# A change to a kernel

A Trainium2 kernel in Tile. Each change is traced through the code before it is run; then its result is given, and at the end why.

## The inputs

From the reference program:

~~~python
D_MODEL = 1024
BATCH = 1
SEQ = 2048
DEPTH = 1
HEAD_DIM = D_MODEL // 16
ATTN_HEADS = 6
ATTN_WIDTH = ATTN_HEADS * HEAD_DIM
ATTN_PATTERNS = ((128, 1), (512, 4), (2048, 16))
HEADS_PER_PATTERN = ATTN_HEADS // len(ATTN_PATTERNS)
CONV_GROUPS = 4
CONV_WIDTH = CONV_GROUPS * HEAD_DIM
CONV_TAPS = 31
LRU_HEADS = 6
LRU_WIDTH = LRU_HEADS * HEAD_DIM
LRU_CONV_TAPS = 4
LRU_C = 8.0
MIX_WIDTH = ATTN_WIDTH + CONV_WIDTH + LRU_WIDTH
D_FF = 4 * D_MODEL
RMS_EPS = 1e-6
LN_EPS = 1e-5
Q0 = 0
K0 = Q0 + ATTN_WIDTH
V0 = K0 + ATTN_WIDTH
CA0 = V0 + ATTN_WIDTH
CG0 = CA0 + CONV_WIDTH
LG0 = CG0 + CONV_WIDTH
LX0 = LG0 + LRU_WIDTH
IN_COLS = LX0 + LRU_WIDTH
kernel_name = "hymba_style_conv_dilattn_rglru_block"
_drawn_inputs = setup_inputs
def setup_inputs(seed: int = 0) -> dict:
    key = jax.random.key(seed)
    ks = jax.random.split(key, 20)
    n = jax.random.normal
    f32 = jnp.float32
    x = n(ks[0], (BATCH, SEQ, D_MODEL), f32)
    norm1_g = 1.0 + 0.02 * n(ks[1], (DEPTH, D_MODEL), f32)
    w_in = n(ks[2], (DEPTH, D_MODEL, IN_COLS), f32) * D_MODEL ** -0.5
    conv_dw_w = n(ks[3], (DEPTH, CONV_TAPS, CONV_WIDTH), f32) * CONV_TAPS ** -0.5
    conv_dw_b = 0.02 * n(ks[4], (DEPTH, CONV_WIDTH), f32)
    conv_ln_g = 1.0 + 0.02 * n(ks[5], (DEPTH, CONV_WIDTH), f32)
    conv_ln_b = 0.02 * n(ks[6], (DEPTH, CONV_WIDTH), f32)
    lru_conv_w = n(ks[7], (DEPTH, LRU_CONV_TAPS, LRU_WIDTH), f32) * LRU_CONV_TAPS ** -0.5
    lru_conv_b = 0.02 * n(ks[8], (DEPTH, LRU_WIDTH), f32)
    blk = LRU_WIDTH // LRU_HEADS
    lru_wa = n(ks[9], (DEPTH, LRU_HEADS, blk, blk), f32) * blk ** -0.5
    lru_ba = 0.02 * n(ks[10], (DEPTH, LRU_WIDTH), f32)
    lru_wx = n(ks[11], (DEPTH, LRU_HEADS, blk, blk), f32) * blk ** -0.5
    lru_bx = 0.02 * n(ks[12], (DEPTH, LRU_WIDTH), f32)
    a_c = jax.random.uniform(ks[13], (DEPTH, LRU_WIDTH), f32, 0.9, 0.999)
    a0 = a_c ** (1.0 / LRU_C)
    lru_lambda = jnp.log(a0) - jnp.log1p(-a0)
    w_out = n(ks[14], (DEPTH, MIX_WIDTH, D_MODEL), f32) * MIX_WIDTH ** -0.5
    norm2_g = 1.0 + 0.02 * n(ks[15], (DEPTH, D_MODEL), f32)
    w_up = n(ks[16], (DEPTH, D_MODEL, D_FF), f32) * D_MODEL ** -0.5
    w_down = n(ks[17], (DEPTH, D_FF, D_MODEL), f32) * D_FF ** -0.5
    final_g = 1.0 + 0.02 * n(ks[18], (D_MODEL,), f32)
    return {"x": x, "norm1_g": norm1_g, "w_in": w_in, "conv_dw_w": conv_dw_w, "conv_dw_b": conv_dw_b,
            "conv_ln_g": conv_ln_g, "conv_ln_b": conv_ln_b, "lru_conv_w": lru_conv_w, "lru_conv_b": lru_conv_b,
            "lru_wa": lru_wa, "lru_ba": lru_ba, "lru_wx": lru_wx, "lru_bx": lru_bx, "lru_lambda": lru_lambda,
            "w_out": w_out, "norm2_g": norm2_g, "w_up": w_up, "w_down": w_down, "final_g": final_g}
def setup_inputs(seed=0):
    import zlib
    import numpy as np
    out = dict(_drawn_inputs(seed))
    spreads = {}
    factors = {'norm1_g': 5.126,
     'conv_dw_b': 31.836,
     'conv_ln_g': 59.464,
     'conv_ln_b': 64.0,
     'lru_ba': 21.866,
     'lru_bx': 43.41,
     'norm2_g': 10.456,
     'final_g': 25.334,
     'lru_conv_b': 5.156}
    for name, (base, spread) in spreads.items():
        noise = np.random.default_rng([zlib.crc32(name.encode()), seed]).standard_normal(out[name].shape)
        drawn = base * np.exp(spread * noise) if base else spread * noise
        out[name] = __import__('jax').numpy.asarray(drawn.astype(out[name].dtype))
    for name, factor in factors.items():
        out[name] = (out[name] * factor).astype(out[name].dtype)
    return out
~~~

## The kernel

This version passes the check below. Parts that the changes do not touch are left out, as marked.

~~~python
import numpy as np
import concourse.bass as bass
import concourse.tile as tile
from concourse import mybir
F32 = mybir.dt.float32
F32R = mybir.dt.float32r
AF = mybir.ActivationFunctionType
OP = mybir.AluOpType
PSUM = bass.MemoryType.PSUM
P = 128
D = 1024
S = 2048
HS = 1024
NB = 512
KT = D // P
F = 4096
HD = 64
KH = KT // 2
TCKW = {"schedule_with_timeline_sim": False}
FT = F // P
NSET = FT // 2
MEAN = 256.0 / D
RMS_EPS = 1e-6
LN_EPS = 1e-5
TAPS = 31
LTAPS = 4
PATTERNS = ((128, 1), (512, 4), (2048, 16))
MASK = -1.0e30
LOW = -10_000_000
Q_T, K_T, V_T, CA_T, CG_T, LG_T, LX_T = 0, 3, 6, 9, 11, 13, 16
MIX_ORDER = [3, 4, 5, 6, 7, 0, 1, 2]
COLUMN_ORDER = ([11, 9, 12, 10, 0, 3, -1, 1, 4, 2, 5, 16, 13, 17, 14, 18, 15],
                [11, 9, 12, 10, 0, 3, 1, 4, 2, 5, 16, 13, 17, -1, 14, 18, 15])
VW = 3 * P
A11, A12, A22, S1, S2, S3, S4, A21 = range(8)
OUT_SHARE, UP_SHARE, DOWN_SHARE = 0.7, 1.0, 1.0
T_AT = ((2, 3), (16, 17), (8, 9), (10, 11), (12, 13), (14, 15))
S_AT = ((0, 1), (4, 5), (6, 7), (18, 19), (20, 21), (22, 23))
PRODUCTS = (1, 2, 7, 6, 4, 5, 3)
MOVING = {1: A11, 2: A12, 7: S3, 6: S2, 4: A22, 5: S1, 3: S4}
VEC = {}
# ... lines 42 to 47 left out
VEC_N = _n
CONST_N = 6 * 256 + P
# ... lines 50 to 70 left out
def body(tc, xt, w_in, w_v, w_out, w_up, w_down, vecs, lru_wa, lru_wx, consts, out):
    nc = tc.nc
    pools = {}
    def pool(name, bufs, space=None, **kw):
        if space is not None:
            kw["space"] = space
        cm = tc.tile_pool(name=name, bufs=bufs, **kw)
        pools[name] = cm
        return cm.__enter__()
    def close(*names):
        for name in names:
            pools.pop(name).__exit__(None, None, None)
# ... lines 83 to 85 left out
    pool("edge", 1, side="right").tile([P, 8], F32, name="edge")
# ... lines 87 to 89 left out
    rounded = [(xa if i < 6 else xb).tile([P, 4 * HS], F32R, name=f"rounded{i}") for i in range(7)]
# ... lines 91 to 94 left out
    def X(i):
        return rounded[i // 4][:, i % 4 * HS:(i % 4 + 1) * HS]
    def ring(tiles):
        at = [0]
        def take():
            at[0] += 1
            return tiles[(at[0] - 1) % len(tiles)]
        return take
    slot = ring([X(i) for i in range(24)])
    wide_ring = ring([X(24 + i // 2)[:, i % 2 * NB:(i % 2 + 1) * NB] for i in range(8)])
    tmp_tile = ring([fp.tile([P, NB], F32, name=f"tmp{i}") for i in range(3)])
    raw_tile = ring([fp.tile([P, NB], F32, name=f"raw{i}") for i in range(5)])
    row_tile = ring([fp.tile([P, HS], F32, name=f"row{i}") for i in range(2)])
    def z_tile():
        return zp.tile([P, HS], F32, name="z", tag="Z")
    def wide_tile():
        return wp.tile([P, HS + 32], F32, name="wide", tag="W")
    def work(h):
        return wide_tile() if h == 0 else mtile()
    def mtile():
        return mp.tile([P, 544], F32, name="m", tag="M")
    def work_pair(h):
        if h == 0:
            t = wp.tile([P, HS + 32], F32R, name="wr", tag="W")
            return t[:, :NB], t[:, NB:HS]
        return tuple(mp.tile([P, 544], F32R, name="mr", tag="M")[:, :NB] for _ in range(2))
    def main_bank():
        return pm.tile([P, NB], F32, name="mm", tag="mm")
    def mix_bank():
        return px.tile([P, NB], F32, name="mb", tag="mb")
    def conv_bank():
        return pc.tile([P, NB], F32, name="cb", tag="cb")
    def low():
        return tc.high_priority(offset=LOW)
    def first():
        return tc.high_priority()
# ... lines 131 to 135 left out
    oscr = tc.dram_tile([3, P, S], F32, name="oscr")
    sscr = tc.dram_tile([3, S, 4], F32, name="sscr")
    rscr = tc.dram_tile([S], F32, name="rscr")
    wscr = tc.dram_tile([3, 2, S], F32, name="wscr")
    mscr = tc.dram_tile([8, P, S], F32, name="mscr")
    xscr = tc.dram_tile([KT, P, S], F32, name="xscr")
    nscr = tc.dram_tile([2, HS], F32, name="nscr")
# ... lines 143 to 149 left out
    ident = cst.tile([P, P], F32, name="ident")
    ones_d = cst.tile([P, P], F32, name="ones_d")
    ones_cr = cst.tile([P, P], F32R, name="ones_cr")
    vec = cst.tile([P, VEC_N], F32, name="vec")
    nc.sync.dma_start(vec, vecs)
    nc.gpsimd.memset(ones_d, 1.0 / D)
    nc.scalar.activation(ones_cr, ones_d, AF.Copy, scale=D / 256.0)
    eps_r = cst.tile([P, 1], F32, name="eps_r")
    nc.gpsimd.memset(eps_r, RMS_EPS)
    eps_l = cst.tile([P, 1], F32, name="eps_l")
    nc.gpsimd.memset(eps_l, LN_EPS)
    rcol = [cst.tile([P, HS // P], F32, name=f"rcol{h}") for h in range(2)]
    splus = cst.tile([P, 16], F32, name="splus")
    stat = [cst.tile([P, 96], F32, name=f"stat{h}") for h in range(2)]
    ncol = [cst.tile([P, 48], F32, name=f"ncol{h}") for h in range(2)]
    def v(name, i=0, n=1):
        at = VEC[name][0] + i
        return vec[:, at:at + n]
    def setup():
        for m, w in enumerate((lru_wa, lru_wx)):
            raw = wide_tile()[:, :3 * P]
            nc.gpsimd.memset(raw, 0.0)
            for t in range(3):
                for j in range(2):
                    nc.sync.dma_start(raw[j * HD:(j + 1) * HD, t * P + j * HD:t * P + (j + 1) * HD], w[2 * t + j])
            gh, gl = X(22)[:, m * 3 * P:(m + 1) * 3 * P], X(23)[:, m * 3 * P:(m + 1) * 3 * P]
            split(raw, gh, gl)
# ... lines 177 to 179 left out
        zero = cst.tile([P, 32], F32, name="zero")
# ... lines 181 to 187 left out
        nc.scalar.activation(w[0], lam, AF.Abs)
        nc.scalar.activation(w[0], w[0], AF.Exp, scale=-1.0)
        nc.vector.tensor_scalar(w[1], w[0], 2.0, None, op0=OP.add)
        nc.vector.reciprocal(w[1], w[1])
# ... lines 192 to 201 left out
        nc.vector.tensor_scalar(w[4], w[2], -8.0, None, op0=OP.mult)
    def split(raw, h, l, scale=None):
        if scale is None:
            nc.scalar.copy(h, raw)
            nc.vector.tensor_sub(l, raw, h.bitcast(F32))
        else:
            nc.scalar.activation(h, raw, AF.Copy, scale=scale)
            nc.vector.scalar_tensor_tensor(l, raw, scale, h.bitcast(F32), op0=OP.mult, op1=OP.subtract)
    def load_w(src):
        n = src.shape[-1]
        raw = raw_tile()[:, :n]
        nc.sync.dma_start(raw, src)
        h, l = wide_ring()[:, :n], wide_ring()[:, :n]
        split(raw, h, l)
        return h, l
    def products(banks, w, n, a, first_, last_):
        wh, wl = w
        ah, al = a
        sl = slice(n * P, (n + 1) * P)
        for b, bank in enumerate(banks):
            cols = slice(b * NB, (b + 1) * NB)
            nc.tensor.matmul(bank, wh[:, sl], ah[:, cols], start=first_, stop=False)
        for b, bank in enumerate(banks):
            cols = slice(b * NB, (b + 1) * NB)
            nc.tensor.matmul(bank, wh[:, sl], al[:, cols], start=False, stop=False)
        for b, bank in enumerate(banks):
            cols = slice(b * NB, (b + 1) * NB)
            nc.tensor.matmul(bank, wl[:, sl], ah[:, cols], start=False, stop=last_)
    def sum_squares(sq, k, blk, src):
        cols = slice(blk * NB, (blk + 1) * NB)
        if k == 0:
            nc.scalar.activation(sq[:, cols], src, AF.Square)
        else:
            t = tmp_tile()
            nc.scalar.activation(t, src, AF.Square)
            nc.vector.tensor_add(sq[:, cols], sq[:, cols], t)
    def total(bank, ones, pair):
        h, l = pair
        with first():
            nc.tensor.matmul(bank, ones, h, start=True, stop=False)
            nc.tensor.matmul(bank, ones, l, start=False, stop=True)
    def quarter_mean(bank, pair):
        nc.tensor.matmul(bank, ones_cr, pair[0], start=True, stop=False)
        nc.tensor.matmul(bank, ones_cr, pair[1], start=False, stop=True)
    def groups(tiles, first_pair, last_pair):
        out_, i = [], 0
        n = len(tiles)
        if first_pair:
            out_.append(tiles[:3])
            i = 3
        stop = n - 2 if last_pair else n
        while i < stop:
            out_.append(tiles[i:i + 1])
            i += 1
        if last_pair:
            out_.append(tiles[stop:])
        return out_
    def project(src, group, acts, nk, evac, hook=None):
        banks = [[main_bank() if i < 2 else mix_bank() for _ in range(2)] for i in range(len(group))]
        w = {}
        if not len(acts):
            acts.between = lambda: w.update({0: load_w(src(group[0], 0))})
        for k in range(nk):
            while len(acts) < k + 1:
                acts.more()
            if hook is not None and k == hook[0]:
                hook[1]()
            for i, t in enumerate(group):
                if k % 4 == 0 and (k or i not in w):
                    w[i] = load_w(src(t, k // 4))
                products(banks[i], w[i], k % 4, acts[k], k == 0, k == nk - 1)
            while len(acts) < (min(k + 2, nk) if k < 4 else nk):
                acts.more()
        for i, t in enumerate(group):
            evac(t, banks[i])
    last_x = [None]
    def inproj(h, after=None):
        sq = row_tile()
        class Acts(list):
            between = None
            def more(self):
                k = len(self)
                hh, ll = slot(), slot()
                for blk in range(2):
                    cols = slice(blk * NB, (blk + 1) * NB)
                    raw = raw_tile()
                    dma = nc.sync.dma_start(raw, xt[k][:, h * HS + blk * NB:h * HS + (blk + 1) * NB])
# ... lines 289 to 293 left out
                    if self.between is not None:
                        self.between()
                        self.between = None
                self.append((hh, ll))
        acts = Acts()
        if h:
            while len(acts) < KT:
                acts.more()
        cols_ = groups(COLUMN_ORDER[h], h == 0, True)
        r1 = row_tile()
        def norm():
            for blk in range(2):
                cols = slice(blk * NB, (blk + 1) * NB)
                pair = [X((8 if h else 16) + i)[:, cols] for i in range(2)]
                split(sq[:, cols], *pair)
                bank = main_bank() if h else (mix_bank, conv_bank)[blk]()
                quarter_mean(bank, pair)
                nc.scalar.activation(r1[:, cols], bank, AF.Sqrt, bias=eps_r, scale=MEAN)
                nc.vector.reciprocal(r1[:, cols], r1[:, cols])
        gates = {}
        held = []
        tok = slice(h * HS, (h + 1) * HS)
        ptok = slice(32 + h * HS, 32 + (h + 1) * HS)
        def evac(t, banks):
            z = z_tile()
            for b, bank in enumerate(banks):
                cols = slice(b * NB, (b + 1) * NB)
                r = r1[:, cols]
                zc = z[:, cols]
                if t < CA_T:
# ... lines 324 to 333 left out
                    if t < K_T:
                        nc.vector.scalar_tensor_tensor(zc, src, HD ** -0.5, r, op0=OP.mult, op1=OP.mult)
                    else:
                        nc.vector.tensor_mul(zc, src, r)
# ... lines 338 to 353 left out
        def project_v():
# ... lines 355 to 362 left out
            for c0 in range(0, HS // P, 4):
                banks = [main_bank()[:, :VW] for _ in range(4)]
                for k in range(KT):
                    wh, wl = load_w(w_v[k])
                    ah, al = acts[k]
                    for i, bank in enumerate(banks):
                        c = slice((c0 + i) * P, (c0 + i + 1) * P)
                        nc.tensor.matmul(bank, ah[:, c], wh, start=k == 0, stop=False)
                        nc.tensor.matmul(bank, ah[:, c], wl, start=False, stop=False)
# ... lines 372 to 379 left out
        for n, grp in enumerate(cols_):
# ... lines 381 to 388 left out
            elif n == 0:
                project(src, grp, acts, KT, lambda t, b_: held.append((t, b_)))
                norm()
                for t, b_ in held:
                    evac(t, b_)
            else:
                project(src, grp, acts, KT, evac)
    def loads(h):
        return nc.gpsimd if h else nc.sync
    def stores(h):
        return nc.gpsimd if h else nc.sync
    def conv_taps(t0, n, early, tiles=(0, 1)):
        tile_, q = wide_tile if early else mtile, nc.sync if early else nc.gpsimd
        us, ys = [], []
        for t in tiles:
            us.append(tile_())
            q.dma_start(us[-1][:, :n + 30], uscr[t][:, t0 + 2:t0 + n + 32])
            ys.append(tile_()[:, :n])
        yield 0
        yield 0
        for k in range(TAPS):
            for t, u, a in zip(tiles, us, ys):
# ... lines 411 to 413 left out
                else:
                    nc.vector.scalar_tensor_tensor(a, u[:, k:k + n], w, a, op0=OP.mult, op1=OP.add)
            if len(tiles) == 2 or k % 2 == 0:
                yield 1.5
        return ys
    def conv_norm(t0, yc, early):
        tile_, q = wide_tile if early else mtile, nc.sync if early else nc.gpsimd
        s = tile_()[:, :NB]
        nc.vector.tensor_add(s, yc[0], yc[1])
# ... lines 423 to 446 left out
        for t, a in enumerate(yc):
            nc.vector.tensor_mul(a, a, s)
            nc.scalar.activation(a, a, AF.Silu, scale=v("conv_ln_g", t), bias=v("conv_ln_b", t))
        yield 1.4
        for t, a in enumerate(yc):
            q.dma_start(mscr[3 + t][:, t0:t0 + NB], a)
        yield 0
    def conv_whole(t0, n, early):
        ys = yield from conv_taps(t0, n, early)
        for c in range(0, n, NB):
            yield from conv_norm(t0 + c, [a[:, c:c + NB] for a in ys], early)
    def conv_ahead(t0):
        a, = yield from conv_taps(t0, HS, True, (0,))
        nc.sync.dma_start(cscr, a)
    def conv_rest(t0):
        for c in range(0, HS, NB):
            other = mtile()[:, :NB]
            nc.gpsimd.dma_start(other, cscr[:, c:c + NB])
            a, = yield from conv_taps(t0 + c, NB, False, (1,))
            yield from conv_norm(t0 + c, [other, a], False)
    state = cst.tile([P, 3], F32, name="state")
    def mtile_r():
        return mp.tile([P, 544], F32R, name="mr", tag="M")[:, :NB]
    def lru_mixer(h):
        n = HS if h == 0 else NB
        for t0 in range(h * HS, (h + 1) * HS, n):
            for t in range(3):
                x = work(h)
                gw = mtile_r()
                loads(h).dma_start(x[:, :n + 3], lscr[t][:, t0 + 29:t0 + n + 32])
                loads(h).dma_start(gw[:, :NB].bitcast(F32), gates_w[t])
                u = work(h)[:, :n]
                if h:
# ... lines 480 to 503 left out
                gg = work(h)[:, :n]
                loads(h).dma_start(gg, gscr[t][:, t0:t0 + n])
                a = work(h)[:, :n]
                nc.scalar.activation(a, r, AF.Exp, scale=splus[:, 12 + t:13 + t])
                nc.scalar.activation(r, r, AF.Tanh, scale=splus[:, 9 + t:10 + t])
                yield 0.7
                nc.scalar.activation(i, a, AF.Square)
# ... lines 511 to 513 left out
                nc.vector.tensor_mul(u, u, r)
                init = 0.0 if t0 == 0 else state[:, t:t + 1]
                nc.vector.tensor_tensor_scan(i, a, u, init, OP.mult, OP.add)
                if t0 + n < S:
                    nc.vector.tensor_copy(state[:, t:t + 1], i[:, n - 1:n])
                yield 2.1
                nc.vector.tensor_mul(gg, gg, i)
                yield 0.7
                stores(h).dma_start(mscr[5 + t][:, t0:t0 + n], gg)
    def attn_loads(h):
        return nc.gpsimd
    def fetch_keys(h, g, bt, half):
        load = attn_loads(h).dma_start
        c0 = h * HS + bt * NB + half * 256
        back = (P, NB, HS)[g]
        own = slice(c0, c0 + 256)
        lead = 0 if c0 < back else P if g == 0 else 256
        width = lead + 256
        raw = mtile()[:, :NB]
        for a in range(2):
            ap = slice(a * HD, (a + 1) * HD)
            load(raw[ap, :].rearrange("p (j n) -> p j n", j=2), zscr[Q_T + g][:, own].rearrange("(j p) n -> p j n", j=2))
        lows = []
        for j in range(2 if lead else 1):
            kl = mtile_r()[:, :width if lead else NB]
            lows.append(kl)
            rows = slice(j * HD, (j + 1) * HD)
            for a in range(2):
                dst = kl[a * HD:(a + 1) * HD, :].bitcast(F32)
                if g == 0 and lead:
                    load(dst, zscr[K_T + g][rows, c0 - lead:c0 + 256])
# ... lines 545 to 548 left out
                else:
                    load(dst.rearrange("p (j n) -> p j n", j=2), zscr[K_T + g][:, own].rearrange("(j p) n -> p j n", j=2))
        vv = mtile()[:, :width]
        vc = slice(g * P, (g + 1) * P)
        if g == 0:
            load(vv.rearrange("p (b c) -> p b c", c=P), vscr[c0 - lead:c0 + 256, vc].rearrange("(b p) c -> p b c", p=P))
        else:
            for at, t in ((lead, 0),) + (((0, back),) if lead else ()):
# ... lines 557 to 561 left out
                else:
# ... lines 563 to 565 left out
                    for e in range(2):
                        load(dst[e * HD:(e + 1) * HD], src[:, at_r:at_r + 2, e, :])
        return raw, lows, vv, lead
    def split_keys(raw, lows, vv, lead):
        qs = mtile_r()
        nc.scalar.copy(qs, raw)
        nc.vector.tensor_sub(qs[HD:, :], raw[HD:, :], qs[HD:, :].bitcast(F32))
        keys = []
        for kl in lows:
            kh = mtile_r()[:, :kl.shape[-1]]
            nc.scalar.copy(kh, kl.bitcast(F32))
            nc.vector.tensor_sub(kl, kl.bitcast(F32), kh.bitcast(F32))
            keys += [(kh, kl)] if lead else [(kh[:, j * 256:(j + 1) * 256], kl[:, j * 256:(j + 1) * 256]) for j in range(2)]
        return qs, keys, vv, lead
    def attention(h):
        sets = [(g, bt, half) for g in range(3) for bt in range(2) for half in range(2)]
        t0 = h * HS
        def bias_of(g):
            b = mtile()[:, :NB]
            attn_loads(h).dma_start(b, consts[:, g * NB:(g + 1) * NB])
            return b
# ... lines 587 to 593 left out
        def batch_end(g, bt, ob):
            nonlocal outs
            if g < 2:
                o = mtile()[:, :NB]
                if g == 0:
                    copies = [lambda: nc.scalar.copy(o, ob)]
                else:
                    copies = [lambda: nc.scalar.copy(o.rearrange("p (s r) -> p r s", r=4), ob.rearrange("p (r s) -> p r s", r=4))]
                saves = [lambda: stores(h).dma_start(oscr[g][:, t0 + bt * NB:t0 + (bt + 1) * NB], o)]
            else:
                if bt == 0:
                    outs = [mtile()[:, :NB] for _ in range(2)]
                oo = ob.rearrange("p (r s) -> p r s", r=8)
                copies = [lambda b=b, o=outs[b]: nc.scalar.copy(
                    o.rearrange("p (s r) -> p r s", r=16)[:, bt * 8:(bt + 1) * 8, :], oo[:, :, b * 32:(b + 1) * 32]) for b in range(2)]
                saves = [] if bt == 0 else [lambda b=b, o=outs[b]: stores(h).dma_start(
                    oscr[g][:, t0 + b * NB:t0 + (b + 1) * NB], o) for b in range(2)]
            if bt == 1:
                saves.append(lambda: store_stats(h, g))
            done.extend((copies, saves))
        def run_done():
            if done:
                for f in done.pop(0):
                    f()
        for n, (g, bt, half) in enumerate(sets):
            for uu in range(2):
                u = half * 2 + uu
                sl = slice(u * P, (u + 1) * P)
                run_done()
                if turn is not None:
# ... lines 624 to 634 left out
                s = conv_bank() if h else mix_bank()
                sb = mtile()[:, :NB]
                lo = 0 if prev else P
                for j in range(2):
                    sc = s[:, j * 256:(j + 1) * 256]
# ... lines 640 to 647 left out
                    nc.vector.tensor_tensor_reduce(
                        sb[:, j * 256 + lo:j * 256 + 256], src, bias[:, j * 256 + lo:(j + 1) * 256],
                        1.0, -3.0e38, OP.add, OP.max, top[:, j:j + 1])
                nc.vector.tensor_scalar(neg, top, -1.0, None, op0=OP.mult)
# ... lines 652 to 655 left out
                for j in range(2):
                    pj = sb[:, j * 256 + lo:j * 256 + 256]
                    nc.scalar.activation(pj, pj, AF.Exp, bias=neg[:, j:j + 1], accum_out=tot[:, j:j + 1])
                if uu == 0 and n + 1 < len(sets):
                    got = fetch_keys(h, *sets[n + 1])
                if uu and half and bt and g < 2:
                    bias = bias_of(g + 1)
                run_done()
                def turned(g=g, bt=bt, u=u, sl=sl, prev=prev, before=before, own=own, ob=ob, sb=sb, vv=vv):
                    pt = mix_bank()
                    with first():
                        for i in range(4):
                            if i % 2 or prev:
                                nc.tensor.transpose(pt[:, i * P:(i + 1) * P], sb[:, i * P:(i + 1) * P], ident)
                    ps = mtile()[:, :NB]
                    if prev:
                        nc.scalar.copy(ps, pt)
# ... lines 673 to 675 left out
                    def values():
                        for j in range(2):
                            hp = slice(j * HD, (j + 1) * HD)
                            with first():
                                if prev:
                                    c = slice(before + j * HD, before + (j + 1) * HD)
                                    nc.tensor.matmul(ob[hp, sl], vv[:, c], ps[:, j * 256:j * 256 + P], start=True, stop=False)
                                c = slice(own + j * HD, own + (j + 1) * HD)
                                nc.tensor.matmul(ob[hp, sl], vv[:, c], ps[:, j * 256 + P:j * 256 + 256], start=not prev, stop=True)
                        if u == 3:
                            batch_end(g, bt, ob)
                    return values
                turn = turned
                if uu and n + 1 < len(sets):
                    qs, keys, vv, lead = split_keys(*got)
                    yield 1.8
# ... lines 692 to 700 left out
    def store_stats(h, g):
        st = stat[h][:, 32 * g:32 * (g + 1)]
        dst = sscr[g][h * HS:(h + 1) * HS]
        if g == 0:
            stores(h).dma_start(dst.rearrange("(u p) f -> p u f", p=P), st.rearrange("p (u f) -> p u f", f=4))
        elif g == 1:
            stores(h).dma_start(dst.rearrange("(b s r) f -> s b r f", b=2, r=4), st.rearrange("p (b r f) -> p b r f", b=2, r=4))
        else:
            for e in range(2):
                stores(h).dma_start(dst.rearrange("(s u e) f -> e s u f", u=8, e=2)[e],
                                    st[e * HD:(e + 1) * HD].rearrange("p (u f) -> p u f", f=4))
    def combine(h):
        t0 = h * HS
        ml = mtile()
        both = ml[:, 128:320].rearrange("p (g w f) -> p g w f", g=3, f=4)
        m = ml[:, 0:48].rearrange("p (g w) -> p g w", g=3)
        l = ml[:, 48:96].rearrange("p (g w) -> p g w", g=3)
        top, tot = ml[:, 96:112], ml[:, 112:128]
        for j in range(2):
            for g in range(3):
                loads(h).dma_start(both[j * HD:(j + 1) * HD, g], sscr[g][t0:t0 + HS].rearrange("(c w) f -> c w f", w=16))
        yield 0
        yield 0
        yield 0
        for j in range(2):
            jp = slice(j * HD, (j + 1) * HD)
            nc.vector.tensor_copy(m[jp], both[jp, :, :, j])
            nc.vector.tensor_copy(l[jp], both[jp, :, :, 2 + j])
        def wide(a):
            return a.unsqueeze(1).to_broadcast([P, 3, 16])
        nc.vector.tensor_max(top, m[:, 0, :], m[:, 1, :])
        nc.vector.tensor_max(top, top, m[:, 2, :])
        nc.vector.tensor_tensor(m, m, wide(top), OP.subtract)
        nc.scalar.activation(m, m, AF.Exp)
        yield 1.2
        nc.vector.tensor_tensor(l, l, m, OP.mult)
        nc.vector.tensor_add(tot, l[:, 0, :], l[:, 1, :])
        nc.vector.tensor_add(tot, tot, l[:, 2, :])
        nc.vector.reciprocal(tot, tot)
        nc.vector.tensor_tensor(m, m, wide(tot), OP.mult)
        yield 1.2
        for g in range(3):
            for j in range(2):
                stores(h).dma_start(wscr[g][j, t0:t0 + HS].rearrange("(c w) -> c w", w=16), m[j * HD:(j + 1) * HD, g, :])
        yield 0
        parts = [(b, g) for b in range(2) for g in range(3)]
        held = []
        def scale():
            c, g, w, o = held.pop(0)
            nc.vector.tensor_mul(o, o, w)
            return c, g, o
        for b, g in parts:
            c = slice(t0 + b * NB, t0 + (b + 1) * NB)
            w = mtile()[:, :NB]
            for j in range(2):
                loads(h).dma_start(w[j * HD:(j + 1) * HD, :], wscr[g][j:j + 1, c].to_broadcast([HD, NB]))
            o = mtile()[:, :NB]
            loads(h).dma_start(o, oscr[g][:, c])
            held.append((c, g, w, o))
            yield 0
            yield 0
            if len(held) == 3:
                c, g, o = scale()
                yield 0.7
                stores(h).dma_start(mscr[g][:, c], o)
        while held:
            c, g, o = scale()
            yield 0.7
            stores(h).dma_start(mscr[g][:, c], o)
    def mixers(h):
        yield from attention(h)
        yield from combine(h)
        if h:
            yield from conv_rest(HS)
        else:
            yield from conv_whole(0, HS, True)
        yield from lru_mixer(h)
    aside, chores, credit = [None], [], [0.0]
    def chore():
        if chores and next(chores[0], chores) is chores:
            chores.pop(0)
    mains, seen = {}, [0]
    held_engines = (mybir.EngineType.PE, mybir.EngineType.DVE, mybir.EngineType.Activation)
    def tick(share):
        chore()
        credit[0] = min(credit[0] + share, 2.0 * share)
        if aside[0] is None or credit[0] <= 0:
            return
        traced = nc.cur_bb.bb.instructions
        for i in traced[seen[0]:]:
            mains[i.engine] = i
        at = len(traced)
        cost = next(aside[0], None)
        for i in traced[at:]:
            if i.engine in held_engines and i.engine in mains:
                tc.add_manual_dep(i, mains[i.engine].name, mybir.DependencyInfo(
                    mybir.DependencyClass.NoSync, mybir.DependencyReason.DATA), reason="step")
        seen[0] = len(traced)
        if cost is None:
            aside[0] = None
        else:
            credit[0] -= cost
    def hi(i):
        return X(i)[:, :NB]
    def lo(i):
        return X(i)[:, NB:]
    def f32(a):
        return a.bitcast(F32)
    def halves(raw, h, l):
        nc.scalar.copy(h, raw)
        nc.vector.tensor_sub(l, raw, f32(h))
    OPS = {A11: (0, 1, 8, 9), S2: (2, 24, 10, 11), S3: (3, 25, 12, 13), S1: (4, 5, 14, 15), A12: (6, 26, 16, 17),
           S4: (7, 27, 18, 19), A22: (20, 21, 22, 23)}
    ACTS = (16, 8)
    CHANNELS = (0, 4, 1, 5, 2, 6, 3, 7)
    def out_at(n):
        return 1 - n // 4 % 2, n % 4 + n // 8 * 4
    def act_load(h, m, n0, n1):
        i, t0 = ACTS[m] + n0, h * HS + m * NB
        k = MIX_ORDER[n0]
        dst = rounded[i // 4].rearrange("p (s b n) -> p s b n", s=4, b=2)[:, i % 4:i % 4 + n1 - n0, 1, :]
        nc.sync.dma_start(f32(dst), mscr[k:k + n1 - n0, :, t0:t0 + NB].rearrange("k p n -> p k n"))
    def act_split(m, n):
        i = ACTS[m] + n
        halves(f32(lo(i)), hi(i), lo(i))
    def out_pair(w, pairs):
        if w in (2, 3):
            return X(20 + 2 * w), X(21 + 2 * w)
        i = w % 4 * 2
        return pairs[i:i + 2]
    def out_load(w, pairs):
        nc.sync.dma_start(f32(out_pair(w, pairs)[1]), out_w[CHANNELS[w]])
    def out_split(w, pairs):
        wh, wl = out_pair(w, pairs)
        halves(f32(wl), wh, wl)
    def out_matmuls(n, pairs, banks, ks):
        m, w = out_at(n)
        wh, wl = out_pair(w, pairs)
        bank = banks[n % 4]
        b0 = ACTS[m]
        for k in ks:
            sl = slice(k * P, (k + 1) * P)
            nc.tensor.matmul(bank, wh[:, sl], hi(b0 + k), start=k == 0, stop=False)
            nc.tensor.matmul(bank, wh[:, sl], lo(b0 + k), start=False, stop=False)
            nc.tensor.matmul(bank, wl[:, sl], hi(b0 + k), start=False, stop=k == KT - 1)
    def out_first(pairs):
        out_load(0, pairs)
        out_load(1, pairs)
        for n0, n1 in ((0, 2), (2, 4), (4, 5), (5, 8)):
            act_load(0, 1, n0, n1)
        last_act = next(i for i in reversed(nc.cur_bb.bb.instructions) if i.engine == mybir.EngineType.Activation)
        with tc.issue_after(last_act):
            out_split(0, pairs)
            for n in range(KT):
                act_split(1, n)
    def out_second(h, pairs):
        if not h:
            out_load(2, pairs)
            out_load(3, pairs)
        for n0, n1 in ((0, 2), (2, 4), (4, 5), (5, 8)):
            act_load(h, 0, n0, n1)
    def low_tiles(h):
        lp = pool(f"low{h}", 1, side="right", reuse_waits="tile")
        wraw = lp.tile([P, 4 * NB], F32, name="wraw")
        more = [lp.tile([P, HS], F32R, name=f"pair{5 + i}") for i in range(3)]
        plain = lp.tile([P, 3 * NB], F32, name="low")
        rest = [lp.tile([P, NB], F32, name=f"low{i}") for i in range(13)]
        at = [wraw[:, i * NB:(i + 1) * NB] for i in range(4)] + [plain[:, i * NB:(i + 1) * NB] for i in range(3)] + rest
        return wraw, plain, at, more
    class Weights:
        def __init__(self, wraw, plain, at, pairs):
            self.wraw, self.plain, self.at, self.pairs = wraw, plain, at, pairs
        def load(self, f):
            at = self.at
            nc.sync.dma_start(at[2], w_up[f][:, 2 * NB:3 * NB])
            nc.sync.dma_start(at[0], w_up[f][:, 0:NB])
            nc.sync.dma_start(at[4 + f % 2 * 2], w_up[f][:, NB:2 * NB])
        def sums(self, f):
            at, b22 = self.at, self.at[4 + f % 2 * 2]
            nc.vector.tensor_sub(at[3], at[2], at[0])
            nc.vector.tensor_sub(at[2], b22, at[2])
            nc.vector.tensor_sub(at[1], b22, at[3])
        def first(self):
            halves(self.wraw[:, :HS], self.pairs[0], self.pairs[1])
        def second(self):
            halves(self.wraw[:, HS:], self.pairs[2], self.pairs[3])
        def load_plain(self, f):
            nc.sync.dma_start(self.at[5], w_up[f][:, 3 * NB:])
        def before_fourth(self):
            nc.vector.tensor_sub(self.at[7], self.at[5], self.at[1])
        def plain_(self, f):
            halves(self.plain[:, f % 2 * NB:f % 2 * NB + HS], self.pairs[4], self.pairs[5])
        def fourth(self):
            halves(self.at[7], self.pairs[6][:, :NB], self.pairs[6][:, NB:])
        def of(self, i, f):
            if i == 4:
                return self.pairs[6][:, :NB], self.pairs[6][:, NB:]
            n, c = {1: (0, 0), 6: (0, 1), 7: (2, 0), 5: (2, 1)}.get(i, (4, (i + f + 1) % 2))
            return [self.pairs[n + j][:, c * NB:(c + 1) * NB] for j in range(2)]
    def sp_order():
        queued, mark = [], [len(nc.cur_bb.bb.instructions)]
        def in_order():
            for i in nc.cur_bb.bb.instructions[mark[0]:]:
                if i.engine == mybir.EngineType.SP:
                    if queued:
                        tc.add_manual_dep(i, queued[-1].name, mybir.DependencyInfo(
                            mybir.DependencyClass.NoSync, mybir.DependencyReason.DATA), reason="queue")
                    queued.append(i)
            mark[0] = len(nc.cur_bb.bb.instructions)
        return in_order
    def outproj(h, wts, banks, begun):
        at, pairs = wts.at, wts.pairs
        e_at = [mtile()[:, :NB] for _ in range(4)] if h else at[16:19]
        es = len(e_at)
        sq, sqt = (at[12], at[14]), at[19]
        names = (A21, A22, S1, A11, A12)
        tiles = [dict(zip(names, [at[i] for i in where])) for where in (
            (0, 1, 2, 3, 4), (5, 6, 7, 13, 15), (11, 5, 9, 7, 13), (10, 8, 3, 15, 17))]
        def where(n):
            m, w = out_at(n)
            return m, CHANNELS[w], slice(h * HS + m * NB, h * HS + (m + 1) * NB)
        def residual(n):
            m, d, tok = where(n)
            nc.sync.dma_start(e_at[n % es], xt[d][:, tok])
        def evac(n):
# ... lines 926 to 928 left out
            g = t[{(1, 0): A21, (1, 1): A22, (0, 0): A11, (0, 1): A12}[m, d // 4]]
            nc.scalar.activation(g, e, AF.Copy, scale=v("norm2_g", d))
            nc.sync.dma_start(xscr[d][:, tok], e)
            if d == 0:
# ... lines 933 to 988 left out
        for k in range(4):
            nc.sync.dma_start(f32(lo(OPS[A22][k])), ascr[k])
        return sq, tiles
    def split_op(op, k, src):
        halves(src, hi(OPS[op][k]), lo(OPS[op][k]))
    def up(h, wts, banks, rest, prologue):
        sq, tiles = rest
# ... lines 996 to 998 left out
        OF = {1: A11, 2: A12, 3: S4, 4: A22, 5: S1, 6: S2, 7: S3}
        def product(i, f, bank, fresh):
            wh, wl = wts.of(i, f)
            for k in range(KH):
                x = OPS[OF[i]][k]
                sl = slice(k * P, (k + 1) * P)
                kw = {} if fresh else {"skip_group_check": True}
                nc.tensor.matmul(bank, wh[:, sl], hi(x), start=fresh and k == 0, stop=False, **kw)
                nc.tensor.matmul(bank, wh[:, sl], lo(x), start=False, stop=False, **kw)
                nc.tensor.matmul(bank, wl[:, sl], hi(x), start=False, stop=k == KH - 1, **kw)
        def put(q, f, t):
            nc.sync.dma_start(fscr[h, q, f], t)
        def squared(t, src):
            with first():
                nc.scalar.activation(t, src, AF.Relu)
            nc.scalar.activation(t, t, AF.Square)
        def start_of(stage):
# ... lines 1016 to 1023 left out
            if stage in (3, 4):
                for k in (2 * stage - 6, 2 * stage - 5):
                    x = OPS[A22][k]
                    split_op(A22, k, f32(lo(x)))
            elif stage == 5:
                wts.fourth()
        done, sums = None, []
        for f in range(NSET + 1):
            last = f == NSET - 1
            def extra(stage):
                if not f:
                    start_of(stage)
                elif last:
                    prologue(stage)
# ... lines 1038 to 1081 left out
            elif not f:
                means = [(mtile_r(), mtile_r()) for m in range(2)]
                for m in range(2):
                    halves(sq[m], *means[m])
            extra(2)
            tick(UP_SHARE)
# ... lines 1088 to 1096 left out
            if not f:
                for m in range(2):
                    bank = conv_bank()
                    quarter_mean(bank, means[m])
                    nc.scalar.activation(sq[m], bank, AF.Identity, bias=eps_r, scale=MEAN)
                    nc.scalar.dma_start(nscr[h:h + 1, m * NB:(m + 1) * NB], sq[m][0:1, :])
            elif not last:
# ... lines 1104 to 1130 left out
    def down_steps(h):
        kept, second = [], []
        def t_tiles(t):
            return [X(i) for i in T_AT[t % 6]]
        def s_tiles(g):
            return [X(i) for i in S_AT[g % 6]]
        def two(a):
            return a.rearrange("p (k n) -> p k n", k=2)
        def s_load(g):
            n, kp = divmod(g, 8)
            nc.sync.dma_start(two(f32(s_tiles(g)[1])),
                              fscr[h, MOVING[PRODUCTS[n]], 2 * kp:2 * kp + 2].rearrange("k p n -> p k n"))
        def s_split(g):
            sh, sl = s_tiles(g)
            halves(f32(sl), sh, sl)
        def t_load(t):
            n, kp = divmod(t, 8)
            i = PRODUCTS[n]
            def block(dst, a, b):
                rows = slice(16 * a + 2 * kp, 16 * a + 2 * kp + 2)
                nc.sync.dma_start(two(dst), w_down[rows, :, b * NB:(b + 1) * NB].rearrange("k p n -> p k n"))
            if i == 1:
                nc.sync.dma_start(two(f32(t_tiles(t)[1])), down_w[2 * kp:2 * kp + 2].rearrange("k p n -> p k n"))
            if i in (2, 7, 5):
                block(kept[kp], *{2: (1, 0), 7: (1, 1), 5: (0, 1)}[i])
            if i in (7, 6, 4, 5, 3):
                block(second[t % 3], *{7: (0, 1), 6: (0, 0), 4: (1, 0), 5: (0, 0), 3: (1, 1)}[i])
        def t_sum(t):
            n, kp = divmod(t, 8)
            i = PRODUCTS[n]
            if i in (7, 5):
                nc.vector.tensor_sub(kept[kp], kept[kp], second[t % 3])
            elif i == 6:
                nc.vector.tensor_add(kept[kp], kept[kp], second[t % 3])
            elif i == 4:
                nc.vector.tensor_sub(kept[kp], second[t % 3], kept[kp])
        def t_split(t):
            n, kp = divmod(t, 8)
            th, tl = t_tiles(t)
            halves(f32(tl) if n == 0 else second[t % 3] if PRODUCTS[n] == 3 else kept[kp], th, tl)
        return s_load, s_split, s_tiles, t_load, t_sum, t_split, t_tiles, kept, second
    def down_prologue(steps):
# ... lines 1173 to 1197 left out
    def down(h, steps, banks, hooks):
        s_load, s_split, s_tiles, t_load, t_sum, t_split, t_tiles, kept, second = steps
        lp = pool(f"early{h}", 1, reuse_waits="tile")
        kept.extend(lp.tile([P, HS], F32, name=f"kept{i}") for i in range(8))
        u = lp.tile([P, 4 * NB], F32, name="u")
        rp = pool(f"late{h}", 1, side="right", reuse_waits="tile")
        z0, z1 = (rp.tile([P, 4 * NB], F32, name=f"z{i}") for i in range(2))
        mrow = rp.tile([P, HS], F32, name="mrow")
        sq = {m: rp.tile([P, NB], F32, name=f"sum{m}") for m in (1, 0)}
        tmps = [rp.tile([P, NB], F32, name=f"square{i}") for i in range(2)]
        vv = rp.tile([P, 4 * NB], F32, name="v")
        sp = pool(f"second{h}", 1, side="right", reuse_waits="tile")
        second.extend(sp.tile([P, HS], F32, name=f"second{i}") for i in range(3))
        def part(t, j):
            return t[:, j * NB:(j + 1) * NB]
        def tok(m):
            return slice(h * HS + m * NB, h * HS + (m + 1) * NB)
        def three(t):
            return t.rearrange("p (j n) -> p j n", j=4)
        def res_load(z, m, dh):
            nc.sync.dma_start(three(z), xscr[4 * dh:4 * dh + 4, :, tok(m)].rearrange("j p n -> p j n"))
        def res_scale(z, m):
            nc.vector.tensor_mul(three(z), three(z), mrow[:, m * NB:(m + 1) * NB].unsqueeze(1).to_broadcast([P, 4, NB]))
        def squares(m, z, fresh):
            for j in range(4):
                if fresh and j == 0:
                    nc.scalar.activation(sq[m], part(z, j), AF.Square)
                else:
                    t = tmps[j % 2]
                    nc.scalar.activation(t, part(z, j), AF.Square)
                    nc.vector.tensor_add(sq[m], sq[m], t)
                if j % 2:
                    yield
        def finish_rest(m, zs, load):
            r = sq[m]
            nc.scalar.activation(tmps[0], mrow[:, m * NB:(m + 1) * NB], AF.Square, scale=(RMS_EPS * D / P) ** 0.5)
            nc.vector.tensor_add(r, r, tmps[0])
            for j in range(4):
# ... lines 1236 to 1240 left out
            pair = mtile_r(), mtile_r()
            halves(r, *pair)
            yield
            bank = conv_bank()
# ... lines 1245 to 1247 left out
            yield
            nc.scalar.activation(r, bank, AF.Sqrt, scale=MEAN)
            yield
            nc.vector.reciprocal(r, r)
            yield
            yield from scaled(m, zs)
        def finish(m, zs, load=None):
# ... lines 1255 to 1265 left out
            nc.scalar.activation(q, part(zs[-1], 3), AF.Square)
            nc.scalar.activation(t, mrow[:, m * NB:(m + 1) * NB], AF.Square, scale=RMS_EPS ** 0.5)
            yield
            bank = conv_bank()
# ... lines 1270 to 1280 left out
        def scaled(m, zs):
            r = sq[m]
            for dh in (1, 0):
                for j in range(4):
                    d = 4 * dh + j
                    y = part(zs[dh], j)
                    nc.vector.scalar_tensor_tensor(y, y, v("final_g", d), r, op0=OP.mult, op1=OP.mult)
                    if j % 2:
                        yield
                        for q in (j - 1, j):
                            (nc.sync if h and not m else nc.gpsimd).dma_start(out[4 * dh + q][:, tok(m)], part(zs[dh], q))
        upto = {"s load": 4, "s split": 2, "load": 6, "sum": 6, "split": 4}
        def ahead(g):
            for name, to, do in (("s load", 6, s_load), ("s split", 3, s_split), ("sum", 4, t_sum), ("split", 3, t_split), ("load", 6, t_load)):
                while upto[name] < min(g + to, 56):
                    do(upto[name])
                    upto[name] += 1
        def matmuls(g, j, kk):
            n, kp = divmod(g, 8)
            (sh, sl), (th, tl) = s_tiles(g), t_tiles(g)
            fresh = PRODUCTS[n] not in (2, 3)
            x = slice(kk * NB, (kk + 1) * NB)
            c = slice(kk * NB + j * P, kk * NB + (j + 1) * P)
            k0, k1 = kp + kk == 0, kp * 2 + kk == 15
            kw = {} if fresh else {"skip_group_check": True}
            nc.tensor.matmul(banks[j], th[:, c], sh[:, x], start=fresh and k0, stop=False, **kw)
            nc.tensor.matmul(banks[j], th[:, c], sl[:, x], start=False, stop=False, **kw)
            nc.tensor.matmul(banks[j], tl[:, c], sh[:, x], start=False, stop=k1, **kw)
        def evac(i, j):
            if i == 1:
                nc.scalar.copy(part(u, j), banks[j])
            elif i == 7:
                nc.scalar.copy(part(vv, j), banks[j])
            elif i == 6:
                nc.vector.tensor_add(part(u, j), part(u, j), banks[j])
            else:
                z = {2: z0, 4: z1, 5: z0, 3: vv}[i]
                nc.vector.tensor_add(part(z, j), part(z, j), banks[j])
        def aside_of(n, kp):
            i = PRODUCTS[n]
            if i == 2:
                if kp == 0:
                    nc.sync.dma_start(mrow, nscr[h:h + 1, :].to_broadcast([P, HS]))
                    res_load(z0, 0, 0)
                elif kp == 3:
# ... lines 1326 to 1347 left out
        for g in range(56):
# ... lines 1349 to 1363 left out
            if kp == 7:
                if i == 6:
                    nc.vector.tensor_add(vv, vv, u)
                elif i == 2:
                    chores.append(squares(0, z0, True))
                    nc.scalar.dma_start(yscr[:, :, tok(0)].rearrange("j p n -> p j n"), three(z0))
                elif i == 4:
                    chores.append(squares(1, z1, True))
                elif i == 5:
                    chores.append(finish(1, (z1, z0)))
            in_order()
        def again():
            nc.gpsimd.dma_start(three(z1), yscr[:, :, tok(0)].rearrange("j p n -> p j n"))
        return finish(0, (z1, vv), again)
    def run(gen):
        for _ in gen:
            pass
# ... lines 1381 to 1388 left out
    def left_pairs(h):
        bp = pool(f"pairs{h}", 1, reuse_waits="tile")
        return [bp.tile([P, HS], F32R, name=f"pair{i}") for i in range(5)]
    pairs = []
    def between(n):
        if n == 4:
            with tc.high_priority(offset=-1000):
                run(conv_ahead(HS))
        elif n == len(COLUMN_ORDER[1]) - 2:
            close("wide")
            pairs.extend(left_pairs(0))
            out_first(pairs)
# ... lines 1401 to 1403 left out
    next(aside[0])
    seen[0] = len(nc.cur_bb.bb.instructions)
    main = pool("banks", 1, PSUM, reuse_waits="tile")
    banks = [main.tile([P, NB], F32, name=f"bank{i}") for i in range(4)]
    begun = 0
    for h in range(2):
# ... lines 1410 to 1417 left out
        def hooks(kp):
            if kp == 0:
                while aside[0] is not None:
                    tick(1e9)
            elif h == 0 and kp == 1:
                close("early0")
                nb = pool("xb1", 1, reuse_waits="tile")
                rounded[6] = nb.tile([P, 4 * HS], F32R, name="rounded7")
# ... lines 1426 to 1428 left out
            elif h == 0:
                for n0, n1 in ((), ((0, 2),), ((2, 4),), ((4, 5), (5, 6)), ((6, 8),), ())[kp - 2]:
                    act_load(1, 1, n0, n1)
                if kp in (3, 5, 6):
                    out_load({3: 1, 5: 2, 6: 3}[kp], state_["pairs"])
# ... lines 1434 to 1461 left out
_LAUNCH = (("xt", (KT, P, S)), ("w_in", (16, P, KT * P)), ("w_v", (KT, P, VW)), ("w_out", (KT, P, KT * P)), ("w_up", (NSET, P, 4 * NB)),
           ("w_down", (FT, P, D)), ("vecs", (P, VEC_N)), ("lru_wa", (6, HD, HD)), ("lru_wx", (6, HD, HD)),
           ("consts", (P, CONST_N)))
def kernel(**inputs):
# ... lines 1466 to 1468 left out
    def lhs(w, m):
        return w.reshape(KT, P, m, P).transpose(2, 1, 0, 3).reshape(m, P, KT * P)
    def chan(x):
        return x.reshape(-1, x.shape[-1] // P, P).transpose(2, 1, 0).reshape(P, -1)
# ... lines 1473 to 1486 left out
    args = [nc.dram_tensor(f"in_{n}", shape, F32, kind="ExternalInput").ap() for n, shape in _LAUNCH]
    out = nc.dram_tensor("out", (KT, P, S), F32, kind="ExternalOutput").ap()
# ... lines 1489 to 1494 left out
~~~

## The check

Each version is built for the chip and then run in the instruction-level simulator with its race detector on. The run must end, and the outputs must be finite and agree with the reference within bounds. A version can fail by a data race, a semaphore race, a deadlock, NaN or inf, wrong values, a read of memory that it has not written, or a refusal by the build. The simulator fills memory that was never written with NaN and refuses most reads of bytes that still belong to an earlier tile. Tile gives a tile its slot at its first write; tiles of one tag take their slots in the order in which the code first writes them, while other ready work may be reordered; a deadlock over slots is found when the kernel is built.

## Change 1, to the kernel above

~~~diff
--- before.py
+++ after.py
@@ -743,30 +743,6 @@
             for j in range(2):
                 stores(h).dma_start(wscr[g][j, t0:t0 + HS].rearrange("(c w) -> c w", w=16), m[j * HD:(j + 1) * HD, g, :])
         yield 0
-        parts = [(b, g) for b in range(2) for g in range(3)]
-        held = []
-        def scale():
-            c, g, w, o = held.pop(0)
-            nc.vector.tensor_mul(o, o, w)
-            return c, g, o
-        for b, g in parts:
-            c = slice(t0 + b * NB, t0 + (b + 1) * NB)
-            w = mtile()[:, :NB]
-            for j in range(2):
-                loads(h).dma_start(w[j * HD:(j + 1) * HD, :], wscr[g][j:j + 1, c].to_broadcast([HD, NB]))
-            o = mtile()[:, :NB]
-            loads(h).dma_start(o, oscr[g][:, c])
-            held.append((c, g, w, o))
-            yield 0
-            yield 0
-            if len(held) == 3:
-                c, g, o = scale()
-                yield 0.7
-                stores(h).dma_start(mscr[g][:, c], o)
-        while held:
-            c, g, o = scale()
-            yield 0.7
-            stores(h).dma_start(mscr[g][:, c], o)
     def mixers(h):
         yield from attention(h)
         yield from combine(h)
@@ -815,14 +791,27 @@
     CHANNELS = (0, 4, 1, 5, 2, 6, 3, 7)
     def out_at(n):
         return 1 - n // 4 % 2, n % 4 + n // 8 * 4
+    shares = {}
     def act_load(h, m, n0, n1):
         i, t0 = ACTS[m] + n0, h * HS + m * NB
         k = MIX_ORDER[n0]
+        if k == 0:
+            for g in range(3):
+                nc.sync.dma_start(f32(lo(i + g)), oscr[g][:, t0:t0 + NB])
+                w = shares[m, n0 + g] = mtile()[:, :NB]
+                for j in range(2):
+                    nc.sync.dma_start(w[j * HD:(j + 1) * HD, :], wscr[g][j:j + 1, t0:t0 + NB].to_broadcast([HD, NB]))
+            return
         dst = rounded[i // 4].rearrange("p (s b n) -> p s b n", s=4, b=2)[:, i % 4:i % 4 + n1 - n0, 1, :]
         nc.sync.dma_start(f32(dst), mscr[k:k + n1 - n0, :, t0:t0 + NB].rearrange("k p n -> p k n"))
     def act_split(m, n):
         i = ACTS[m] + n
-        halves(f32(lo(i)), hi(i), lo(i))
+        x = f32(lo(i))
+        if (m, n) in shares:
+            w = shares.pop((m, n))
+            nc.vector.tensor_mul(w, w, x)
+            x = w
+        halves(x, hi(i), lo(i))
     def out_pair(w, pairs):
         if w in (2, 3):
             return X(20 + 2 * w), X(21 + 2 * w)
~~~

### Trace

1. The diff, hunk by hunk.
 - Hunk 1 removes the tail of `combine`: the reads of `wscr` and `oscr`, the `scale()` multiply, and `stores(h).dma_start(mscr[g][:, c], o)` for g = 0, 1, 2. It touches tag "M" and DRAM `mscr` planes 0 to 2.
 - Hunk 2a adds the dict `shares`, keyed by (m, n).
 - Hunk 2b adds an `if k == 0` branch in `act_load`. It loads `oscr[g]` into `lo(i + g)`, takes three `mtile()` slots, fills them with `wscr` broadcasts on the SP queue, and returns.
 - Hunk 2c changes `act_split`: with a share present, it multiplies into `w` and splits from `w`.

2. Hunk 1, the waits and writes that go with it. The removed code held the only printed writer of `mscr` planes 0, 1 and 2. The remaining writers are `mscr[3 + t]` in `conv_norm` with t in 0, 1 (planes 3, 4), and `mscr[5 + t]` in `lru_mixer` with t in 0..2 (planes 5, 6, 7). The question is whether any read of planes 0 to 2 survives; step 5 takes it up. The generator loses its `yield` values, which changes only pacing: `tick` ends on `cost is None` either way. The weights are still stored to `wscr`, and `oscr` still gets its stores through `saves`.

3. Hunk 2b, the new branch with the call (0 or 1, m, 5, 8). `MIX_ORDER = [3, 4, 5, 6, 7, 0, 1, 2]`, so n0 = 5 gives k = 0. For m = 1, `ACTS[1]` = 8, i = 13, and the loop fills `lo(13)`, `lo(14)`, `lo(15)`: tile `rounded[3]`, quarters 1, 2, 3, columns 512 to 1023 of each. For m = 0, `ACTS[0]` = 16, i = 21, filling `lo(21)` to `lo(23)` in `rounded[5]`.
 - Shapes: `oscr[g][:, t0:t0 + NB]` is [128, 512], and `f32(lo(i + g))` is [128, 512].
 - `w[j * HD:(j + 1) * HD, :]` is [64, 512], from `wscr[g][j:j + 1, ...]` broadcast to [64, 512]; j = 0 and 1 cover all 128 partitions.
 - The keys are (m, 5), (m, 6), (m, 7), matching `act_split(m, n)` for those n.
 With these arguments the branch covers all three planes.

4. Is the loaded data ready, and are the operands legal? `wscr` is written in `combine` on `stores(h)`, and `oscr` in `batch_end`. Both are DRAM tiles of the context whose accesses are tracked, so the SP reads wait on those stores even though the h = 1 stores come from the Pool queue. The Trainium skill's DMA page states that a dependent DMA needs the earlier one's completion semaphore and that sharing a queue is no substitute; the tracked dependency supplies that wait. For half 1, `hooks` at kp == 0 runs `while aside[0] is not None: tick(1e9)`, so an active generator is drained before the kp = 5 loads are traced. The DMA operands are SBUF and DRAM. That part holds.

5. Every printed call of `act_load`, by hand.
 - `out_first`: (0, 1) with (0, 2), (2, 4), (4, 5), (5, 8). Values of k: 3, 5, 7, 0. The first three keep the old path on planes 3-4, 5-6, 7; the last takes the new branch.
 - `out_second`: the same four ranges with m = 0, the same k values.
 - `hooks`: `for n0, n1 in ((), ((0, 2),), ((2, 4),), ((4, 5), (5, 6)), ((6, 8),), ())[kp - 2]: act_load(1, 1, n0, n1)`. kp = 2: nothing. kp = 3: (0, 2), k = 3. kp = 4: (2, 4), k = 5. kp = 5: (4, 5), k = 7, then (5, 6), k = 0. kp = 6: (6, 8), k = `MIX_ORDER[6]` = 1. kp = 7: nothing.
 The attention planes are therefore divided over two calls here, unlike in the other two callers.

6. The kp = 5 call (1, 1, 5, 6). k is 0, so the branch loops `for g in range(3)` without looking at n1. t0 = 1024 + 512 = 1536. It fills `lo(13)`, `lo(14)`, `lo(15)` from `oscr[0..2][:, 1536:2048]` and sets `shares[1, 5]`, `shares[1, 6]`, `shares[1, 7]`. The right values are in place at this point.

7. The kp = 6 call (1, 1, 6, 8). k = 1, so `if k == 0` is false and the old path runs. i = 8 + 6 = 14, `rounded[14 // 4]` = `rounded[3]`, and `i % 4:i % 4 + n1 - n0` = 2:4, so the destination is `lo(14)` and `lo(15)`. The source is `mscr[k:k + n1 - n0, :, t0:t0 + NB]` = `mscr[1:3, :, 1536:2048]`. By step 2 the printed code has no writer of planes 1 and 2 left. This DMA reads 2 x 128 x 512 fp32 of DRAM never written and lays it over the good `oscr` data.

8. Could anything else fill those bytes or skip the call? Parts of `conv_norm`, `lru_mixer` and `hooks` are left out, but the printed stores there address planes 3 to 7, and the removed loop was the one that wrote `mscr[g]`. The hook call is guarded by `elif h == 0`, which holds on the first pass of `for h in range(2)`; `down` has 56 steps with kp 0..7, and the lines deciding in which product `hooks` runs are left out. The printed table reaches kp = 6 in any pass that reaches its later entries, and the pass must load half 1 of m = 1 for the kernel to work at all. No printed line closes the suspicion.

9. What follows from that data? `act_split(1, 6)` finds its share, so `nc.vector.tensor_mul(w, w, x)` runs with x = `f32(lo(14))`. The bytes are the simulator's NaN fill, so the product is NaN; `halves` spreads it into `hi(14)` and `lo(14)`, and the same happens for n = 7 with `lo(15)`. `out_matmuls` then accumulates it into every output channel of tokens 1536 to 2047. The NaN is a consequence of the unwritten read, which comes first.

10. Remaining places, briefly.
 - `act_split`: `tensor_mul(w, w, x)` on VectorE has two SBUF inputs, both starting at partition 0, so the Vector page's quadrant hazard does not arise. `halves(x, hi(i), lo(i))` reads `w` and writes `lo(i)` after the multiply has read it; tracked order covers it.
 - Tag "M": three slots are held from each load to its split, up to three more from `out_second`, beside four `e_at` tiles for h = 1. The number of slots is in a line left out, so a slot cycle cannot be formed or excluded on the page; it stays a minor risk.

11. Forecast. The fault that is met on every schedule is the kp = 6 hook, where the new branch keys on k == 0 while the range is split as (5, 6) and (6, 8), so `mscr[1:3]` is read with its writer gone. A deadlock over tag "M" slots is only possible. The failure to expect is a read of DRAM never written, with NaN as its visible sequel.

Verdict before the run: it reads memory that it has not written, or goes out of bounds (chance of passing: 3 in 100).

### Result

The version produced NaN or inf.

~~~text
NonfiniteError: mscr_117 has 131072 nan elements, 100%
~~~

## Trying a fix

Step 7 found it: the hook's call (1, 1, 6, 8) has k = 1, misses `if k == 0`, and reads `mscr[1:3]`, whose writer is gone. The message's 131072 NaN elements in `mscr_117` are those 2 x 128 x 512 values.

~~~diff
--- before.py
+++ after.py
@@ -796,10 +796,10 @@
         i, t0 = ACTS[m] + n0, h * HS + m * NB
         k = MIX_ORDER[n0]
-        if k == 0:
-            for g in range(3):
-                nc.sync.dma_start(f32(lo(i + g)), oscr[g][:, t0:t0 + NB])
+        if k < 3:
+            for g in range(n1 - n0):
+                nc.sync.dma_start(f32(lo(i + g)), oscr[k + g][:, t0:t0 + NB])
                 w = shares[m, n0 + g] = mtile()[:, :NB]
                 for j in range(2):
-                    nc.sync.dma_start(w[j * HD:(j + 1) * HD, :], wscr[g][j:j + 1, t0:t0 + NB].to_broadcast([HD, NB]))
+                    nc.sync.dma_start(w[j * HD:(j + 1) * HD, :], wscr[k + g][j:j + 1, t0:t0 + NB].to_broadcast([HD, NB]))
             return
         dst = rounded[i // 4].rearrange("p (s b n) -> p s b n", s=4, b=2)[:, i % 4:i % 4 + n1 - n0, 1, :]
~~~

Every attention range now takes the new branch and loads exactly its own planes: (5, 6) fills `lo(13)`, (6, 8) fills `lo(14)` and `lo(15)`. That also keeps kp = 5 off X(14) and X(15), the pair `T_AT[5]` that the last product likely still reads there. Three "M" tiles are still taken, now as one and two; their changed order among other "M" tiles is the remaining risk, a small one since the failing version was built. Chance of passing: 83 in 100.

The patched version passed the check.

The run confirms that serving each range plane by plane cures the fault, with the changed order of "M" tiles no obstacle; the patched version was not run on a chip. It gives up nothing of the change and keeps the hook's split. That kp 5 would have disturbed `T_AT[5]` was a guess at left-out lines: the hook's place among the matmuls is not printed, and no run tested it alone.

## Why change 1 failed

The rule comes from the code: every plane that is read needs a writer, and where a change takes the writer of some planes away, their reader has to move to the new source for every range of its callers that covers any of those planes. Before the change, `combine` stored planes 0 to 2 to `mscr`, and `act_load` read `mscr[k:k + n1 - n0]` for any range, so the split in `hooks` did no harm. A chip would be harmed too (not run): stale DRAM would overwrite good attention data before the split.

The trace in hindsight. The forecast named the right fault, but its verdict filed it as a read of unwritten memory, while the run reported it as NaN or inf. Step 7 decided it, with step 5's table of callers and step 2's count of the remaining `mscr` writers. The checker reported the NaN already at the `mscr` source, before the spread that step 9 follows.

Step 8 leaned on partly left-out lines. The message and the passing patch together settle that the call was made and that no hidden store had filled those planes; which product runs `hooks` stays unprinted. Step 10's doubt over tag "M" is settled as far as these versions go: the failing one was built, and the patched version, which also takes three slots per m, passed.

Step 6 called the values in place without asking whether X(14) and X(15) were free at kp 5. By `T_AT`, step 53 of `down`, which is kp 5 of the last product, reads that pair; whether the early load would have come before those reads rests on left-out lines and was not tested.

To carry over. When a change removes the writer of some planes and redirects their reader by a test on the first index, run that test for every caller's range, including callers that split the range differently.
